# A change to a kernel

A Trainium2 kernel in Tile. Each change is traced through the code before it is run; then its result is given, and at the end why.

## The inputs

From the reference program:

~~~python
D_MODEL = 1024
BATCH = 1
SEQ = 512
DEPTH = 2
GRID_W = 64
CTX_LEN = 256
NORM_EPS = 1e-6
ROPE_THETA = 10000.0
RET_HEADS = 4
RET_DK = 128
RET_DV = 256
RET_CHUNK = 128
SWA_HEADS = 16
SWA_KV_HEADS = 2
SWA_HD = 64
WINDOW = 128
GA_HEADS = 8
GA_KV_HEADS = 2
GA_HD = 128
Q_BLOCK = 128
N_EXPERTS = 16
N_GROUPS = 4
EXPERTS_PER_GROUP = N_EXPERTS // N_GROUPS
TOP_K = 2
D_EXPERT = 512
MOE_BLOCK = 128
RET_QK = RET_HEADS * RET_DK
RET_V = RET_HEADS * RET_DV
SWA_Q = SWA_HEADS * SWA_HD
SWA_KV = SWA_KV_HEADS * SWA_HD
GA_Q = GA_HEADS * GA_HD
GA_KV = GA_KV_HEADS * GA_HD
SPLITS = (RET_QK, RET_QK, RET_V, RET_V, SWA_Q, SWA_KV, SWA_KV, GA_Q, GA_KV, GA_KV, D_MODEL, D_MODEL, D_MODEL)
D_IN = 2 * RET_QK + 2 * RET_V + SWA_Q + 2 * SWA_KV + GA_Q + 2 * GA_KV + 3 * D_MODEL
kernel_name = 'hybrid_retention_swa_gqa_moe_dit'
_drawn_inputs = setup_inputs
def setup_inputs(seed: int = 0) -> dict:
    key = jax.random.key(seed)
    ks = jax.random.split(key, 24)
    f32 = jnp.float32
    nrm = jax.random.normal
    def w(k, shape, fan_in, scale=1.0):
        return nrm(k, shape, f32) * (scale * fan_in ** -0.5)
    def gain(k, shape):
        return 1.0 + 0.02 * nrm(k, shape, f32)
    decay0 = jnp.log(2.0 ** (5.0 + jnp.arange(RET_HEADS, dtype=f32)) - 1.0)
    return {
        'x': nrm(ks[0], (BATCH, SEQ, D_MODEL), f32),
        'c': nrm(ks[1], (BATCH, D_MODEL), f32),
        'ctx': nrm(ks[2], (BATCH, CTX_LEN, D_MODEL), f32),
        'c_ctx': nrm(ks[3], (D_MODEL,), f32),
        'w_mod': w(ks[4], (DEPTH, D_MODEL, 6 * D_MODEL), D_MODEL, 0.5),
        'b_mod': 0.01 * nrm(ks[5], (DEPTH, 6 * D_MODEL), f32),
        'g_norm1': gain(ks[6], (DEPTH, D_MODEL)),
        'g_norm2': gain(ks[7], (DEPTH, D_MODEL)),
        'w_in': w(ks[8], (DEPTH, D_MODEL, D_IN), D_MODEL),
        'ret_decay_logit': decay0 + 0.1 * nrm(ks[9], (DEPTH, 2, RET_HEADS), f32),
        'swa_sink': 0.5 * nrm(ks[10], (DEPTH, SWA_HEADS), f32),
        'g_qnorm': gain(ks[11], (DEPTH, GA_HD)),
        'g_knorm': gain(ks[12], (DEPTH, GA_HD)),
        'w_br_ret': w(ks[13], (DEPTH, RET_V, D_MODEL), RET_V),
        'w_br_swa': w(ks[14], (DEPTH, SWA_Q, D_MODEL), SWA_Q),
        'w_br_ga': w(ks[15], (DEPTH, GA_Q, D_MODEL), GA_Q),
        'w_out': w(ks[16], (DEPTH, D_MODEL, D_MODEL), D_MODEL),
        'w_router': w(ks[17], (D_MODEL, N_EXPERTS), D_MODEL),
        'b_router': 0.01 * nrm(ks[18], (N_EXPERTS,), f32),
        'w_gate': w(ks[19], (DEPTH, N_EXPERTS, D_MODEL, D_EXPERT), D_MODEL),
        'w_up': w(ks[20], (DEPTH, N_EXPERTS, D_MODEL, D_EXPERT), D_MODEL),
        'w_down': w(ks[21], (DEPTH, N_EXPERTS, D_EXPERT, D_MODEL), D_EXPERT),
        'g_final': gain(ks[22], (D_MODEL,)),
    }
def setup_inputs(seed=0):
    import zlib
    import numpy as np
    out = dict(_drawn_inputs(seed))
    spreads = {}
    factors = {'g_norm1': 2.807, 'swa_sink': 64.0, 'g_qnorm': 5.292, 'g_knorm': 8.0, 'g_final': 7.955}
    for name, (base, spread) in spreads.items():
        noise = np.random.default_rng([zlib.crc32(name.encode()), seed]).standard_normal(out[name].shape)
        drawn = base * np.exp(spread * noise) if base else spread * noise
        out[name] = __import__('jax').numpy.asarray(drawn.astype(out[name].dtype))
    for name, factor in factors.items():
        out[name] = (out[name] * factor).astype(out[name].dtype)
    return out
~~~

## The kernel

This version passes the check below. Parts that the changes do not touch are left out, as marked.

~~~python
import math
from contextlib import ExitStack
import concourse.bass as bass
import concourse.tile as tile
from concourse import mybir
from concourse._compat import with_exitstack
F32 = mybir.dt.float32
F32R = mybir.dt.float32r
BF16 = mybir.dt.bfloat16
I32 = mybir.dt.int32
AF = mybir.ActivationFunctionType
OP = mybir.AluOpType
AX = mybir.AxisListType
D = 1024
NIMG, NCTX = 4, 2
NE = 16
EPS = 1e-6
BIG = 1 << 20
RAWB = 4
# ... lines 20 to 26 stand in the diff
    def __init__(self):
        self.raw = self.h = self.l = self.raw_pool = self.part_pool = None
class Weights:
    def __init__(self, nc, specs):
        self.nc, self.specs = nc, specs
        self.loaded = self.made = self.taken = 0
        self.chunks = {}
        self.live = {}
        self.limit = self.stop = len(specs)
        self.owed = None
    def set_pools(self, phase, raw, parts, next_raw, next_parts):
        self.phase = phase
        self.pools = {"raw": raw, "parts": parts, "next_raw": next_raw, "next_parts": next_parts}
        self.load()
    def _room(self, what, i, n):
        kind, phase = self.specs[i][1:]
        for p, tag, cap in self.pools[what if phase == self.phase else "next_" + what]:
            if self.live.get(id(p), 0) + n <= cap:
                self.live[id(p)] = self.live.get(id(p), 0) + n
                return p, tag
        return None
    def load(self):
        while self.loaded < min(self.limit, len(self.specs)):
            i = self.loaded
            ap, kind, phase = self.specs[i]
            if callable(ap):
                ap = ap()
                if ap is None:
                    return
            at = self._room("raw", i, 1)
            if at is None:
                return
            c = self.chunks[i] = Chunk()
            c.raw_pool = at[0]
            c.raw = at[0].tile([128, 1024], F32, tag=at[1], name=f"raw{i}")
            self.nc.sync.dma_start(c.raw, ap)
            self.loaded += 1
    def make(self):
        i = self.made
        if i >= min(self.stop, len(self.specs)):
            return False
        self.load()
        if i >= self.loaded:
            return False
        kind = self.specs[i][1]
        c = self.chunks[i]
        if kind != "raw":
            at = self._room("parts", i, 2)
            if at is None:
                return False
            c.part_pool = at[0]
            c.h = at[0].tile([128, 1024], F32R, tag=at[1], name=f"wh{i}")
            c.l = at[0].tile([128, 1024], F32R, tag=at[1], name=f"wl{i}")
            self.nc.scalar.copy(c.h, c.raw)
            self.low()
            self.owed = c, kind
        self.made += 1
        return True
    def low(self):
        if self.owed:
            c, kind = self.owed
            self.owed = None
            self.nc.vector.tensor_tensor(c.l, c.raw, c.h.bitcast(F32), op=OP.subtract)
            if kind == "split":
                self.free_raw(c)
    def pump(self, n=1, ahead=64):
        for _ in range(n):
# ... lines 94 to 96 left out
    def get(self):
# ... lines 98 to 102 left out
        if self.owed and self.owed[0] is c:
# ... lines 104 to 109 left out
    def free(self, c):
        if c.part_pool is None:
# ... lines 112 to 115 left out
def tile_dit(ctx, tc, a, out):
# ... lines 117 to 119 left out
    const = ctx.enter_context(tc.tile_pool(name="const", bufs=1))
    raw_p = ctx.enter_context(tc.tile_pool(name="raw", bufs=RAWB))
    pool0 = ctx.enter_context(tc.tile_pool(name="pool0", bufs=PG0))
    dram = ctx.enter_context(tc.tile_pool(name="dram", bufs=1, space=bass.MemoryType.DRAM))
    psum = ctx.enter_context(tc.tile_pool(name="psum", bufs=2, space=PSUM))
# ... lines 125 to 130 left out
    def small(shape, dtype, name, bufs=1):
        return const.tile(shape, dtype, tag=name, name=name, bufs=bufs)
# ... lines 133 to 140 left out
    def split(h, l, src):
        nc.scalar.copy(h, src)
        nc.vector.tensor_tensor(l, src, h.bitcast(F32), op=OP.subtract)
    BLK = ["A0", "A1", "S0", "S1", "R0", "R1", "R2", "R3", "U0", "U1", "Gr0", "Gr1", "Gs0", "Gs1", "Ga0", "Ga1"]
    WIN = {b: i for i, b in enumerate(["AK"] + BLK)}
    modd = {l: dram.tile([2, 6, D], F32, name=f"modd{l}") for l in range(2)}
# ... lines 147 to 152 left out
    xa = {l: dram.tile([6, 128, D], F32, name=f"xa{l}") for l in range(2)}
    xb = {0: dram.tile([6, 128, D], F32, name="xb0")}
    h2d = {l: dram.tile([(6 - 2 * l) * 128, D], F32, name=f"h2d{l}") for l in range(2)}
    yd = {l: dram.tile([2 * (6 - 2 * l) * 128, D], F32, name=f"yd{l}") for l in range(2)}
    tabd = {l: dram.tile([768 * NE, 4], I32, name=f"tabd{l}") for l in range(2)}
# ... lines 158 to 164 left out
    def moe_plan(l):
        seq = [("G", 0)]
        for s in range(NE):
            seq.append(("U", s))
            both = [("G", s + 1), ("D", s)] if s + 1 < NE else [("D", s)]
# ... lines 170 to 176 left out
        total, slots = 4 * len(mod_blocks(l)), 3 * nm * 2
# ... lines 178 to 186 left out
    def w_of(l, what, e, c):
        w = a[{"G": "w_gate", "U": "w_up", "D": "w_down"}[what]][l]
        return w[e, c] if isinstance(e, int) else w[bass.ds(e, 1), c].rearrange("o p n -> (o p) n")
    def w_src(l, what, s, c):
        if fixed(l, s) is not None:
# ... lines 192 to 196 left out
    for kind, l, b in plan:
        how, ph = "split", 2 * l
        if kind == "br":
# ... lines 200 to 202 left out
            for m in range(6 if l == 0 else 4):
                specs.append((o_src(l, b, m), how, ph))
                for n in range(2):
                    if m == 0:
                        specs += [(a["w_br"][l, b, n][c], how, ph) for c in range(4)]
                    for _ in range(share.pop(0)):
# ... lines 209 to 225 left out
    def layer_rows(l):
# ... lines 227 to 243 left out
        nc.vector.tensor_tensor(sp[:, 1, :], sink, sinkr[:, :, 0].bitcast(F32), op=OP.subtract)
# ... lines 245 to 281 left out
    wr = small([128, 8, NE], F32, "wr")
    br = small([128, NE], F32, "br")
# ... lines 284 to 293 left out
    nc.vector.tensor_tensor(scT[:, :, 32:34], sc0, scT[:, :, 0:2].bitcast(F32), op=OP.subtract)
# ... lines 295 to 301 left out
    def late_consts():
        for t, n in ((c128, "c128"), (s128, "s128"), (c64, "c64"), (s64, "s64"), (wr, "w_router")):
            nc.sync.dma_start(t, a[n])
        nc.sync.dma_start(br, bc(a["b_router"], NE))
# ... lines 306 to 332 left out
    def mod_gen(l, n, pool, tag):
        v, half = divmod(n, 2)
        def two(name):
            t = pool.tile([2, 1024], F32, tag=tag, name=f"{name}{l}_{n}")
# ... lines 337 to 359 left out
        def fin():
# ... lines 361 to 364 left out
            if g is not None:
# ... lines 366 to 380 left out
    def mod_row(pool, tag, l, j, v, name):
        t = pool.tile([128, D], F32, tag=tag, name=name)
        nc.sync.dma_start(t, bc(modd[l][j, v, :], D))
        return t
    def rstd_of(ss, n, cnt, four=1.0):
        r = small([128, 8], F32, "rstd", bufs=4)
# ... lines 387 to 389 left out
    def row_rstd(x, scratch):
        ss = small([128, 8], F32, "ss", bufs=4)
        nc.scalar.activation(scratch, x, AF.Square, accum_out=ss[:, 0:1])
        return rstd_of(ss[:, 0:1], D, 1)
    def norm_mod(x, h, G, SH, r=None):
        r = row_rstd(x, h) if r is None else r
        nc.vector.scalar_tensor_tensor(h, x, r[:, 0:1], G, op0=OP.mult, op1=OP.mult)
        if SH is not None:
# ... lines 398 to 406 left out
    def dense_block(nm, ms, stat, evac, n=512, cols=None, before=None, when=2):
# ... lines 408 to 419 left out
        for i, u in order:
            m = ms[i]
            if u == 0:
                if before:
                    before(i, m)
                acc[i] = acc_tile(f"ps{nm}_{m}")
# ... lines 426 to 451 left out
    def wide_block(nm, ms, evac, before, more):
        xc = ws.get()
        chunks = []
        for i, m in enumerate(ms):
# ... lines 456 to 459 left out
            for n in range(2):
                ps = acc_tile(f"ps{nm}_{m}{n}")
# ... lines 462 to 481 left out
                yield from more()
# ... lines 483 to 501 left out
    def mixer(l):
        att = ExitStack()
        kv = att.enter_context(tc.tile_pool(name=f"kv{l}", bufs=5))
        pp = att.enter_context(tc.tile_pool(name=f"pp{l}", bufs=6))
        ot = att.enter_context(tc.tile_pool(name=f"ot{l}", bufs=4))
        hp = att.enter_context(tc.tile_pool(name=f"hp{l}", bufs=HP))
# ... lines 508 to 514 left out
        def n1_load(m):
# ... lines 516 to 518 left out
            t = [p.tile([128, D], F32, tag="kv" if p is kv else "ot", name=f"n1{l}{m}{i}") for i, p in enumerate(pick)]
# ... lines 520 to 543 left out
        def n1_put(m):
# ... lines 545 to 547 left out
            ps = [oac_tile(f"h1t{l}_{m}{i}") for i in range(2)]
            for k in range(8):
                nc.tensor.transpose(ps[k // 4][:, k % 4 * 128:k % 4 * 128 + 128], t[:, k * 128:(k + 1) * 128], ident)
            hh = pool0.tile([128, D], F32R, tag="pg", name=f"hH{l}_{m}")
            hl = pool0.tile([128, D], F32R, tag="pg", name=f"hL{l}_{m}")
# ... lines 553 to 564 left out
            for c, f in halves:
                nc.vector.tensor_tensor(hl[:, c], f[:, c], hh[:, c].bitcast(F32), op=OP.subtract)
# ... lines 567 to 574 left out
        if l:
            ws.pump(4)
            gt2 = [[pp.tile([128, 512], F32, tag="P", name=f"gt2{j}{n}") for n in range(2)] for j in range(2)]
# ... lines 578 to 589 left out
        else:
# ... lines 591 to 594 left out
            for n, g in enumerate(gens):
                for i, _ in enumerate(g):
# ... lines 597 to 653 left out
        def head_rstd(src, nh, scr):
            ss = small([128, 8], F32, "ss", bufs=4)
# ... lines 656 to 702 left out
        def dense_gen():
            for kind, ll, b in mixer_plan(l):
# ... lines 705 to 711 left out
                elif b[0] == "R":
# ... lines 713 to 720 left out
        def pause(n):
            for _ in range(n):
                yield
        class Step:
            def __init__(self, kts, need, load, prep, score, vstat, out, pre=None, extra=0):
# ... lines 726 to 728 left out
                self.ns = self.nk + extra
                self.groups = [list(range(i, min(i + 2, len(kts)))) for i in range(0, len(kts), 2)]
                self.P = {}
                self.pend = None
            def S(self, h):
                if h == 0:
                    self.st = small([128, 4, 4], F32, "st", bufs=3)
# ... lines 736 to 738 left out
                nc.vector.reduce_max(st[:, 1, h:h + 1], s[:, 0:self.ns], axis=AX.X, negate=True)
                self.P[h] = pp.tile([128, 768], F32, tag="P", name="P")
                nc.scalar.activation(self.P[h][:, 0:self.ns], s[:, 0:self.ns], AF.Exp, bias=st[:, 1, h:h + 1],
                                     accum_out=st[:, 2, h:h + 1])
            def N(self, h):
                st = self.st
                nc.vector.reciprocal(st[:, 3, h:h + 1], st[:, 2, h:h + 1])
                nc.vector.tensor_scalar(self.P[h][:, 0:self.nk], self.P[h][:, 0:self.nk], st[:, 3, h:h + 1], None,
                                        op0=OP.mult)
            def stage(self, j):
# ... lines 749 to 754 left out
                if j < ng:
                    pt = att_tile("pt")
                    for h in range(4):
                        for gi, i in enumerate(self.groups[j]):
                            nc.tensor.transpose(pt[:, gi * 512 + h * 128:gi * 512 + (h + 1) * 128],
                                                self.P[h][:, i * 128:(i + 1) * 128], ident)
                if self.pend is not None:
# ... lines 762 to 767 left out
                if j < ng:
# ... lines 769 to 773 left out
                    for gi, (i, ph, pl) in enumerate(self.pend):
                        nc.vector.tensor_tensor(pl, pt[:, gi * 512:gi * 512 + 512], ph.bitcast(F32), op=OP.subtract)
# ... lines 776 to 833 left out
        def swa_pre():
# ... lines 835 to 846 left out
            for m in range(0, 6, 2):
# ... lines 848 to 854 left out
                for g in range(2):
# ... lines 856 to 859 left out
                    for o in range(2):
                        nc.vector.scalar_tensor_tensor(kT[g][o * 64:(o + 1) * 64, 1, c], src, 0.125,
                                                       here.bitcast(F32), op0=OP.mult, op1=OP.subtract)
# ... lines 863 to 867 left out
        def swa_step(g, qt, quad):
# ... lines 869 to 877 left out
            def prep():
# ... lines 879 to 885 left out
                for x in range(2):
# ... lines 887 to 889 left out
                    nc.vector.tensor_tensor(qs[ol:oh, :, x, :], pv4[lo:hi], qs[lo:hi, :, x, :].bitcast(F32),
                                            op=OP.subtract)
                qsh[g, qt] = qs
            def score(h, s):
# ... lines 894 to 912 left out
                lastb = {c0 // 512: i for i, (c0, _, _, _) in enumerate(ops)}
# ... lines 914 to 985 left out
        def ret_gen():
            ksc = 128.0 ** -0.5
            tl = {}
            def ld(h, m):
# ... lines 990 to 992 left out
                nc.sync.dma_start(t[:, c0:512], nat[l, f"R{h}"][m, :, c0:512])
                tl[h, m] = t
            def finish(h, qts, o):
# ... lines 996 to 1002 left out
                ss = small([128, 8], F32, "ss", bufs=4)
# ... lines 1004 to 1026 left out
            for h in range(4):
                blk = f"R{h}"
                ds = kv.tile([128, 1408], F32, tag="kv", name=f"rds{l}{h}")
                di = pp.tile([128, 704], F32, tag="P", name="rdi")
                d2 = pp.tile([128, 704], F32, tag="P", name="rd2")
# ... lines 1032 to 1069 left out
                for grp in range(2 if ctx_q else 1):
# ... lines 1071 to 1078 left out
                    for ki, kt in enumerate(kts + [None]):
                        nxt = None
                        if kt is not None:
# ... lines 1082 to 1096 left out
                        if pend is not None:
# ... lines 1098 to 1105 left out
                        if kt is not None:
                            yield 1500
                    if (grp == 1 or not ctx_q) and h < 3:
                        yield from need(*[(f"R{h + 1}", m) for m in range(6)])
# ... lines 1110 to 1131 left out
    def merge(l):
        late = ExitStack()
        ex = late.enter_context(tc.tile_pool(name=f"ex{l}", bufs=EX[l]))
        st = ExitStack()
        bo = st.enter_context(tc.tile_pool(name=f"bo{l}", bufs=PG1))
        rt = st.enter_context(tc.tile_pool(name=f"rt{l}", bufs=1))
# ... lines 1138 to 1140 left out
        ws.set_pools(2 * l, [(raw_p, "raw", RAWB)], [(pool0, "pg", PG0)], [(raw_p, "raw", RAWB), (ex, "ex", EX[l])], [])
        def page(name, dtype=F32):
            return bo.tile([128, D], dtype, tag="pg1", name=name)
        y = {m: page(f"y{l}_{m}") for m in ms}
# ... lines 1145 to 1156 left out
        at = [0]
        yT = {}
        def make_yT(m):
            ps = transpose8(y[m], f"yt{l}_{m}")
            hh = pool0.tile([128, D], F32R, tag="pg", name=f"yH{l}_{m}")
            hl = pool0.tile([128, D], F32R, tag="pg", name=f"yL{l}_{m}")
# ... lines 1163 to 1174 left out
        def more():
            for _ in range(share.pop(0)):
                yield next(mods)
        def branch_gen():
            for b in (2, 1, 0):
# ... lines 1180 to 1193 left out
                def before(i, m, b=b):
                    if b == 2 and i == 1 and l == 0:
                        rows1.append(layer_rows(1))
                    if b == 1 and i == 0:
                        R.prepare()
# ... lines 1199 to 1203 left out
                yield from wide_block(f"b{b}", ms, evac, before=before, more=more)
            assert next(mods, None) is None and not share
        R = Router(tc, nc, rt, small, l, nm, tri, ones, br, oac_tile, tabd[l])
# ... lines 1207 to 1212 left out
        def load_x(m):
            if m < nm:
                xo[m] = page(f"xo{l}_{m}")
                nc.sync.dma_start(xo[m], x_src(m))
        def second(m):
            j = 1 if m >= NIMG else 0
            h = page(f"h2_{l}_{m}")
# ... lines 1220 to 1228 left out
            ps = transpose8(h, f"h2t{l}_{m}")
            hf = page(f"h2T{l}_{m}")
# ... lines 1231 to 1233 left out
            lo = oac_tile(f"lg{l}_{m}")
            for k in range(8):
                mm(lo[:, 0:NE], hf[:, k * 128:(k + 1) * 128], wr[:, k, :], k == 0, k == 7)
            yield from R.tile(m, lo)
# ... lines 1238 to 1245 left out
        def out_phase():
            cap(PG0 - 4)
            def mod_rows(j):
                for t, v in ((gt1, 2), (g2, 4), (sh2, 3)):
                    t.append(mod_row(bo, "pg1", l, j, v, f"m{v}_{l}{j}"))
            mod_rows(0)
            load_x(0)
            load_x(1)
            ws.limit = last_out[l] + FIRST
            ws.load()
            steps = {}
            def step(m):
                if 0 <= m < nm:
                    if m not in steps:
                        steps[m] = second(m)
                    next(steps[m], None)
            chunks = []
            for m in ms:
                if m in (1, nm - 1):
                    assert ws.made == last_out[l], (ws.made, last_out[l])
                    ws.set_pools(2 * l, [(raw_p, "raw", RAWB)], [],
                                 [(raw_p, "raw", RAWB), (ex, "ex", EX[l]),
                                  (pool0, "pg", PG0 - (4 if m == 1 else 2))], [])
                at = {k: (lambda b=b: step(m - b)) for k, b in HOOKS.items()}
                if m == NIMG - 1 and nm > NIMG:
                    at[1, 6] = lambda: mod_rows(1)
                if m + 1 < nm:
                    at[YT] = lambda: make_yT(m + 1)
                XH, XL = yT[m]
                for n in range(2):
                    ps = acc_tile(f"pso_{m}{n}")
                    for k in range(8):
                        if (n, k) in at:
                            at[n, k]()
                        if k == 3:
                            run_conts()
                        if m == 0 and k % 2 == 0:
                            chunks.append(ws.get())
                        c = chunks[4 * n + k // 2]
                        wh = c.h.rearrange("p (k n) -> p k n", k=2)[:, k % 2, :]
                        wl = c.l.rearrange("p (k n) -> p k n", k=2)[:, k % 2, :]
                        mm3(ps, XH[:, k, :], XL[:, k, :], wh, wl, k == 0, k == 7)
                        if k % 2:
                            ws.pump(1)
                            if m == nm - 1:
                                ws.free(c)
                    evac_o(m, n, ps)
            ws.set_pools(2 * l, [(raw_p, "raw", RAWB)], [],
                         [(raw_p, "raw", RAWB), (ex, "ex", EX[l]), (pool0, "pg", PG0)], [])
            last = nm - 1
            for m in (last, last - 1, last, last - 1, last, last - 2, last, last - 1, last, last):
                step(m)
            for m in ms:
                assert next(steps[m], 0) == 0, m
        drive(branch_gen(), [2500])
        out_phase()
        R.finish()
        st.close()
        return R, late, ex
    def moe(l, R, late, ex):
        nm = 6 if l == 0 else 4
        T = nm * 128
        st = ExitStack()
        mw = st.enter_context(tc.tile_pool(name=f"mw{l}", bufs=MW))
# ... lines 1310 to 1317 stand in the diff
            return t
        def x_parts():
            return mx.tile([128, D], F32R, tag="xH", name="xH"), mx.tile([128, D], F32R, tag="xL", name="xL")
        def X(t):
            ps = transpose8(t, "xbt")
            hh, hl = x_parts()
            split(hh, hl, ps)
            return eight(hh), eight(hl)
        def up_mm(ps, x, h, lo, k0, first, last):
            WH = h.rearrange("p (k n) -> p k n", k=2)
            WL = lo.rearrange("p (k n) -> p k n", k=2)
            for kk in range(2):
                k = k0 + kk
                mm3(ps, x[0][:, k, :], x[1][:, k, :], WH[:, kk, :], WL[:, kk, :], first and kk == 0, last and kk == 1)
        def hidT_tile():
            return mx.tile([128, 2, 4, 128], F32R, tag="hidT", name="hidT", bufs=2 if PAIRS[l] else 1)
        def yo_tile():
            return mx.tile([128, D], F32, tag="yo", name="yo", bufs=YO[l])
        def gs_tile():
            return mx.tile([128, 512], F32, tag="gs", name="gs")
        def hidden_T(hid):
            tp = oac_tile("hidt")
            for k in range(4):
                nc.tensor.transpose(tp[:, k * 128:(k + 1) * 128], hid[:, k * 128:(k + 1) * 128], ident)
            hp2 = hidT_tile()
            split(hp2[:, 0].rearrange("p k t -> p (k t)"), hp2[:, 1].rearrange("p k t -> p (k t)"), tp)
            return hp2
        def down_mm(ps, hT_, h, lo, k):
            for n in range(2):
                c = slice(n * 512, (n + 1) * 512)
                mm3(ps[:, c], hT_[:, 0, k, :], hT_[:, 1, k, :], h[:, c], lo[:, c], k == 0, k == 3)
        if PAIRS[l]:
            srec = mx.tile([128, NS, 4], I32, tag="srec", name="srec", bufs=1)
            prec = mx.tile([128, 4, 4], I32, tag="prec", name="prec", bufs=1)
        gt2row = None
        if l == 1:
            gt2row = mx.tile([128, D], F32, tag="gt2", name="gt2row", bufs=1)
            nc.sync.dma_start(gt2row, bc(modd[1][0, 5, :], D))
        def finish_block(ps, r):
            yo = yo_tile()
            w = r[:, 2:3].bitcast(F32)
            if l == 0:
                nc.scalar.activation(yo, ps, AF.Copy, scale=w)
            else:
                nc.vector.scalar_tensor_tensor(yo, ps, w, gt2row, op0=OP.mult, op1=OP.mult)
            nc.gpsimd.indirect_dma_start(
                out=yd[l], out_offset=bass.IndirectOffsetOnAxis(ap=r[:, 1:2], axis=0),
                in_=yo, in_offset=None, bounds_check=2 * T - 1, oob_is_err=False)
        def used(ch):
            ws.pump(2, LEAD)
            ws.free(ch)
        def silu(gp, gs=None):
            gs = gs_tile() if gs is None else gs
            nc.scalar.activation(gs, gp, AF.Silu)
            return gs
        def late_block(j):
            r = mx.tile([128, 4], I32, tag="rec2", name="rec2", bufs=1)
            at = mx.tile([128, 1], I32, tag="at2", name="at2", bufs=1)
            nc.vector.tensor_copy(at, R.at[:, bass.ds(j, 1)])
            R.record(r, at)
            e = nc.values_load(R.more_e[0:1, bass.ds(j, 1)], engines=[mybir.EngineType.SP], min_val=0, max_val=NE - 1)
            w = [[mw.tile([128, 1024], dt, tag="mw", name=f"w2{i}{n}") for n, dt in enumerate((F32, F32R, F32R))]
                 for i in range(LB)]
            def part(what, i):
                raw, h, lo = w[i % LB]
# ... lines 1383 to 1389 stand in the diff
            gs2 = silu(g)
            nc.vector.tensor_tensor(gs2, gs2, u, op=OP.mult)
            h2 = hidden_T(gs2)
            yp2 = att_tile("yp2")
# ... lines 1394 to 1401 stand in the diff
            r = place(l, s)
            return [srec[:, r, :]] + ([prec[:, r, :]] if s in PAIRS[l] else [])
        recs = [rec_of(s) for s in range(NE)]
        queue = [r for rr in recs for r in rr]
        xg = []
# ... lines 1407 to 1413 stand in the diff
            for s in range(AHEAD, NE):
                slot_e[l, s] = nc.values_load(R.order[0:1, place(l, s):place(l, s) + 1],
                                              engines=[mybir.EngineType.SP], min_val=0, max_val=NE - 1)
            ws.load()
        ws.pump(LEAD, LEAD)
        xs = {0: [X(xg.pop(0))]}
        next_gather()
        if PAIRS[l]:
            for r in range(len(PAIRS[l])):
                R.record(prec[:, r, :], R.pat[:, r:r + 1])
        def gate(s, c0, c1, ps):
            for c in range(c0, c1):
                ch = ws.get()
                for i, x in enumerate(xs[s]):
                    up_mm(ps[i], x, ch.h, ch.l, 2 * c, c == 0, c == 3)
                used(ch)
        def products(s, name):
            return [acc_tile(name)] + ([oac_tile(name + "2")] if len(recs[s]) == 2 else [])
        gp = products(0, "g")
        gate(0, 0, 4, gp)
        gs = [silu(g) for g in gp]
        if PAIRS[l]:
            R.sort_records(srec, gs_tile())
        for s in range(NE):
            nx = s + 1 < NE
            pair = len(recs[s]) == 2
            if nx and not pair:
                xs[s + 1] = [X(xg.pop(0))]
                next_gather()
            up = products(s, "u")
# ... lines 1444 to 1458 stand in the diff
                hT_ = [hidden_T(h) for h in gs]
                if nx:
                    gate(s + 1, HIDAT, 4, gp)
                    gs = [silu(g) for g in gp]
            yp = [att_tile("yps") for _ in recs[s]]
            for k in range(4):
                ch = ws.get()
                for y, h in zip(yp, hT_):
                    down_mm(y, h, ch.h, ch.l, k)
                used(ch)
            ws.low()
            for y, r in zip(yp, recs[s]):
                finish_block(y, r)
            if pair and nx:
                gp = products(s + 1, "g")
                gate(s + 1, 0, 4, gp)
                gs = [silu(g) for g in gp]
            xs.pop(s)
        st.close()
        late.close()
    for l in range(2):
        ws.set_pools(2 * l, *mixer_pools)
        mixer(l)
        moe(l, *merge(l))
    def page(name):
        return pool0.tile([128, D], F32, tag="pg", name=name)
    gf = page("gf")
    nc.sync.dma_start(gf, bc(a["g_final"], D))
    xt, y0, y1, rs = {}, {}, {}, {}
    for m in range(NIMG):
        xt[m] = page(f"cx{m}")
        nc.sync.dma_start(xt[m], xa[1][m])
    for m in range(NIMG):
        y0[m], y1[m] = page(f"cy{m}"), page(f"cz{m}")
        nc.sync.dma_start(y0[m], yd[1][m * 128:(m + 1) * 128, :])
        nc.sync.dma_start(y1[m], yd[1][512 + m * 128:512 + (m + 1) * 128, :])
    def last(m):
        nc.vector.scalar_tensor_tensor(xt[m], xt[m], rs[m][:, 0:1], gf, op0=OP.mult, op1=OP.mult)
        nc.sync.dma_start(out[0, m * 128:(m + 1) * 128, :], xt[m])
    for m in range(NIMG):
        nc.vector.tensor_tensor(xt[m], xt[m], y0[m], op=OP.add)
        nc.vector.tensor_tensor(xt[m], xt[m], y1[m], op=OP.add)
        rs[m] = row_rstd(xt[m], y0[m])
        if m:
            last(m - 1)
    last(NIMG - 1)
QUANTUM = {0: 2000, 1: 2150}
QRET = {0: 2000, 1: 2150}
# ... lines 1507 to 1513 stand in the diff
ST0 = 0
HIDAT = 2
YT = (0, 2)
HOOKS = {(0, 0): 1, (0, 1): 2, (0, 4): 1, (0, 5): 3, (1, 0): 2, (1, 3): 1}
LEAD = 3
FIRST = 22
NEXT = 28
def fixed(l, s):
    if not PAIRS[l]:
        return s
    return NS + s if s < AHEAD else None
def place(l, s):
    if s in PAIRS[l]:
        return PAIRS[l].index(s)
    rest = [i for i in range(AHEAD, NE) if i not in PAIRS[l]]
    return len(PAIRS[l]) + rest.index(s)
class Router:
    def __init__(self, tc, nc, rt, small, l, nt, tri, ones, br, oac_tile, tabd):
        self.tc, self.nc, self.rt, self.l, self.nt = tc, nc, rt, l, nt
        self.tri, self.ones, self.br = tri, ones, br
        self.oac_tile, self.tabd = oac_tile, tabd
        self.rec = small([128, NE, 4], I32, "rec")
        self.order = small([128, NS], I32, "order")
        self.orderf = small([128, NS], F32, "orderf")
        self.pat = small([128, 4], I32, "pat")
        self.eidx = small([128, NE], F32, "eidx")
        self.more_e = small([128, SLOTS], I32, "more_e")
        self.nmore = small([128, 1], I32, "nmore")
        self.at = small([128, SLOTS], I32, "more_at")
        self.spacer = small([1, 1], F32, "spacer")
        self.scat = []
    def prepare(self):
        nc, nt, rt, l = self.nc, self.nt, self.rt, self.l
        T = nt * 128
        self.recs = rt.tile([128, 6, 2, 4], I32, name=f"recs{l}")
        nc.vector.memset(self.recs, 0)
        nc.gpsimd.iota(self.recs[:, 0:nt, :, 0], pattern=[[128, nt], [0, 2]], base=0, channel_multiplier=1)
        nc.gpsimd.iota(self.recs[:, 0:nt, :, 1], pattern=[[128, nt], [T, 2]], base=0, channel_multiplier=1)
        nc.gpsimd.iota(self.eidx, pattern=[[1, NE]], base=0, channel_multiplier=0,
                       allow_small_or_imprecise_dtypes=True)
        self.before = rt.tile([128, 4, 4], F32, name=f"before{l}")
        nc.gpsimd.iota(self.before, pattern=[[1, 4], [-1, 4]], base=0, channel_multiplier=0,
                       allow_small_or_imprecise_dtypes=True)
        nc.vector.tensor_scalar(self.before, self.before, 0.0, None, op0=OP.is_gt)
        self.bw = rt.tile([128, 10, NE], F32, name=f"bw{l}")
        self.sl = rt.tile([128, 2, SLOTS, NE], F32, name=f"sl{l}")
        if PAIRS[l]:
            self.so = rt.tile([128, NS, NS], F32, name=f"so{l}")
        self.slot = rt.tile([128, SLOTS], F32, name=f"slot{l}")
        self.rows = rt.tile([128, SLOTS], F32, name=f"rows{l}")
        nc.gpsimd.iota(self.slot, pattern=[[1, SLOTS]], base=0, channel_multiplier=0,
                       allow_small_or_imprecise_dtypes=True)
        nc.gpsimd.iota(self.rows, pattern=[[128 * NE, SLOTS]], base=128 * NE, channel_multiplier=NE,
                       allow_small_or_imprecise_dtypes=True)
        ini = rt.tile([128, 96, 4], I32, name=f"ini{l}")
        nc.vector.memset(ini, 0)
        nc.vector.memset(ini[:, :, 1], BIG)
        nc.sync.dma_start(self.tabd.rearrange("(p r) f -> p r f", p=128), ini)
        self.cum = rt.tile([128, 7, NE], BF16, name=f"cum{l}")
        self.cumf = rt.tile([128, 7, NE], F32, name=f"cumf{l}")
# ... lines 1574 to 1576 left out
    def ranks(self, out, b, ng, n, tmp):
# ... lines 1578 to 1586 left out
        nc.vector.reduce_sum(out, t0, axis=AX.X)
    def tile(self, m, lo):
        nc, rt, l = self.nc, self.rt, self.l
        tt = nc.vector.tensor_tensor
        stt = nc.vector.scalar_tensor_tensor
        w = rt.tile([128, 16, NE], F32, tag="rw", name=f"rw{l}_{m}", bufs=2)
        s = w[:, 0, :]
        nc.scalar.activation(s, lo[:, 0:NE], AF.Sigmoid)
# ... lines 1595 to 1603 left out
        stt(top, rk, 2.0, b4, op0=OP.is_lt, op1=OP.mult)
        gs = w[:, 12, 0:4]
        nc.vector.reduce_sum(gs, top, axis=AX.X)
        gr = w[:, 12, 4:8]
        self.ranks(gr[:, None, :], gs[:, None, :], 1, 4, (t0[:, 0:1], t1[:, 0:1]))
# ... lines 1609 to 1612 left out
        for j in range(2):
            stt(M[:, j, :].rearrange("p (g e) -> p g e", e=4), rk, float(j), sel16, op0=OP.is_equal, op1=OP.mult)
        bb = rt.tile([128, NE], BF16, tag="bb", name=f"bb{l}_{m}", bufs=2)
        tt(bb, M[:, 0, :], M[:, 1, :], op=OP.add)
        tt(self.cumf[:, m + 1, :], self.cumf[:, m, :], bb, op=OP.add)
        nc.vector.tensor_copy(self.cum[:, m + 1, :], self.cumf[:, m + 1, :])
        two = [128, 2, NE]
        tt(w[:, 2:4, :], M, s[:, None, :].to_broadcast(two), op=OP.mult)
        ww = w[:, 15, 0:4]
        nc.vector.reduce_sum(ww[:, 0:2], w[:, 2:4, :], axis=AX.X)
        tt(ww[:, 2:3], ww[:, 0:1], ww[:, 1:2], op=OP.add)
        nc.vector.reciprocal(ww[:, 3:4], ww[:, 2:3])
        wd = self.recs[:, m, :, 2:3].bitcast(F32)
        nc.vector.tensor_scalar(wd[:, :, 0], ww[:, 0:2], ww[:, 3:4], None, op0=OP.mult)
        yield
        ps = self.oac_tile(f"rk{l}_{m}")
        nc.tensor.matmul(ps[:, 0:NE], self.tri, bb, start=True, stop=False)
        nc.tensor.matmul(ps[:, 0:NE], self.ones, self.cum[:, m, :], start=False, stop=True)
        row = w[:, 4, :]
        stt(row, ps[:, 0:NE], float(NE), self.eidx, op0=OP.mult, op1=OP.add)
        tt(w[:, 6:8, :], M, row[:, None, :].to_broadcast(two), op=OP.mult)
        nc.vector.reduce_sum(w[:, 15, 4:6], w[:, 6:8, :], axis=AX.X)
        nc.vector.tensor_copy(self.idx[:, m, :], w[:, 15, 4:6])
        for j in range(2):
            nc.gpsimd.memset(self.spacer, 0.0)
            st = nc.gpsimd.indirect_dma_start(
                out=self.tabd, out_offset=bass.IndirectOffsetOnAxis(ap=self.idx[:, m, j:j + 1], axis=0),
                in_=self.recs[:, m, j, :], in_offset=None)
            for o in self.scat:
                self.tc.declare_no_dep(st.ins, o.ins, reason="each record has a row of its own")
            self.scat.append(st)
        yield
    def finish(self):
        nc, nt = self.nc, self.nt
        ps = self.oac_tile(f"cnt{self.l}")
        nc.tensor.matmul(ps[:, 0:NE], self.ones, self.cum[:, nt, :], start=True, stop=True)
        nc.scalar.dma_start(self.rec.rearrange("p e f -> p (e f)"),
                            self.tabd.rearrange("(s e) f -> s (e f)", e=NE)[0:128, :])
        self.blocks(ps[:, 0:NE])
    def record(self, out, at):
        self.nc.gpsimd.indirect_dma_start(
            out=out, out_offset=None, in_=self.tabd,
            in_offset=bass.IndirectOffsetOnAxis(ap=at, axis=0))
    def running(self, a, b, n):
        nc = self.nc
        d = 1
        while d < n:
            nc.vector.tensor_tensor(b[:, d:n], a[:, d:n], a[:, 0:n - d], op=OP.add)
            nc.vector.tensor_copy(b[:, 0:d], a[:, 0:d])
            a, b = b, a
            d *= 2
        return a
    def blocks(self, count):
        nc = self.nc
        tt, ts, stt = nc.vector.tensor_tensor, nc.vector.tensor_scalar, nc.vector.scalar_tensor_tensor
        w, sl, slot, rows = self.bw, self.sl, self.slot, self.rows
        P = len(PAIRS[self.l])
        extra, taken = w[:, 0], w[:, 1]
# ... lines 1671 to 1679 stand in the diff
            tt(rank, self.eidx[:, 0:NS], c, op=OP.subtract)
            ts(rank, rank, c[:, NS - 1:NS], None, op0=OP.add)
            stt(t, c, -1.0, rank, op0=OP.add, op1=OP.subtract)
            tt(t, t, more, op=OP.mult)
            tt(rank, rank, t, op=OP.add)
            nc.vector.memset(taken, 0.0)
            stt(taken[:, 0:NS], rank, float(P), more, op0=OP.is_lt, op1=OP.mult)
            tt(extra, extra, taken, op=OP.subtract)
            shape = [128, NS, NS]
            m = self.so
            places = self.eidx[:, 0:NS, None].to_broadcast(shape)
            experts = self.eidx[:, None, 0:NS].to_broadcast(shape)
            tt(m, rank[:, None, :].to_broadcast(shape), places, op=OP.is_equal)
            tt(m, m, experts, op=OP.mult)
            nc.vector.reduce_sum(self.orderf, m, axis=AX.X)
            nc.vector.tensor_copy(self.order, self.orderf)
            ts(self.pat[:, 0:P], self.orderf[:, 0:P], rows[:, 0:1], None, op0=OP.add)
        a = self.running(w[:, 0], w[:, 7], NE)
        shape = [128, SLOTS, NE]
        m, c = sl[:, 0], sl[:, 1]
        total = a[:, None, :].to_broadcast(shape)
        tt(m, total, slot[:, :, None].to_broadcast(shape), op=OP.is_le)
        tt(c, total, m, op=OP.mult)
        e, k = w[:, 8, 0:SLOTS], w[:, 9, 0:SLOTS]
        nc.vector.reduce_sum(e, m, axis=AX.X)
        nc.vector.reduce_max(k, c, axis=AX.X)
        ts(e, e, float(NE - 1), None, op0=OP.min)
        stt(k, k, -128.0 * NE, rows, op0=OP.mult, op1=OP.add)
        tt(k, k, e, op=OP.add)
        if P:
            tt(m, self.eidx[:, None, :].to_broadcast(shape), e[:, :, None].to_broadcast(shape), op=OP.is_equal)
            tt(m, m, taken[:, None, :].to_broadcast(shape), op=OP.mult)
            b = w[:, 5, 0:SLOTS]
            nc.vector.reduce_sum(b, m, axis=AX.X)
# ... lines 1714 to 1720 stand in the diff
        n = NS * NS
        shape = [128, NS, NS]
        one = scratch[:, 0:n].rearrange("p (r e) -> p r e", r=NS)
        t = scratch[:, n:2 * n].rearrange("p (r e) -> p r e", r=NS)
        f = scratch[:, 2 * n:2 * n + NS]
        tt(one, self.orderf[:, :, None].to_broadcast(shape), self.eidx[:, None, 0:NS].to_broadcast(shape),
           op=OP.is_equal)
        for i in range(3):
            src = self.rec[:, 0:NS, i]
            if i == 2:
                src = self.rec[:, :, 2:3].bitcast(F32)[:, 0:NS, 0]
            tt(t, one, src[:, None, :].to_broadcast(shape), op=OP.mult)
            if i == 2:
                nc.vector.reduce_sum(srec[:, :, 2:3].bitcast(F32)[:, :, 0], t, axis=AX.X)
            else:
                nc.vector.reduce_sum(f, t, axis=AX.X)
                nc.vector.tensor_copy(srec[:, :, i], f)
def _layout(np, inputs):
    f = lambda n: np.asarray(inputs[n])
    def chunked(w):
        w = w.reshape(w.shape[:-1] + (w.shape[-1] // 1024, 1024))
        return np.moveaxis(w, -2, -3)
    r = {}
    r["x"] = f("x")[0]
    r["ctx"] = f("ctx")[0]
    r["cc"] = np.stack([f("c")[0], f("c_ctx")], 0).reshape(2, 8, 128).transpose(2, 1, 0)
    r["w_mod"] = f("w_mod").reshape(2, 8, 128, 12, 512).transpose(0, 3, 2, 1, 4).reshape(2, 12, 128, 4096)
    r["w_mod"] = chunked(r["w_mod"])
    r["b_mod"] = f("b_mod")
    r["g_norm1"], r["g_norm2"] = f("g_norm1"), f("g_norm2")
    start, widths = {}, [("q_r", 512), ("k_r", 512), ("v_r", 1024), ("u_r", 1024), ("q_s", 1024), ("k_s", 128),
                         ("v_s", 128), ("q_a", 1024), ("k_a", 256), ("v_a", 256), ("a_r", 1024), ("a_s", 1024),
                         ("a_a", 1024)]
    at = 0
    for n, w in widths:
        start[n] = at
        at += w
    win = f("w_in")
    col = lambda n, c0, c1: list(range(start[n] + c0, start[n] + c1))
    blocks = [col("k_a", 0, 128) + col("v_a", 0, 128) + col("k_a", 128, 256) + col("v_a", 128, 256)]
    for n in ("q_a", "q_s"):
        blocks += [col(n, 0, 512), col(n, 512, 1024)]
    for h in range(4):
        blocks.append(col("q_r", h * 128, h * 128 + 128) + col("k_r", h * 128, h * 128 + 128)
                      + col("v_r", h * 256, h * 256 + 256))
    for n in ("u_r", "a_r", "a_s", "a_a"):
        blocks += [col(n, 0, 512), col(n, 512, 1024)]
    r["w_in"] = np.stack([win[:, :, b].reshape(2, 8, 128, 512).transpose(0, 2, 1, 3).reshape(2, 128, 4096)
                          for b in blocks], 1)
    sk = col("k_s", 0, 128) + col("v_s", 0, 128)
    r["w_sk"] = win[:, :, sk].reshape(2, 8, 128, 256).transpose(0, 2, 1, 3).reshape(2, 128, 2048)
    ret, swa, ga = f("w_br_ret"), f("w_br_swa"), f("w_br_ga")
    rows = []
    for g in range(2):
        for quad in range(2):
            for j in range(2):
# ... lines 1777 to 1828 left out
~~~

## The check

Each version is built for the chip and then run in the instruction-level simulator with its race detector on. The run must end, and the outputs must be finite and agree with the reference within bounds. A version can fail by a data race, a semaphore race, a deadlock, NaN or inf, wrong values, a read of memory that it has not written, or a refusal by the build. The simulator fills memory that was never written with NaN and refuses most reads of bytes that still belong to an earlier tile. Tile gives a tile its slot at its first write; tiles of one tag take their slots in the order in which the code first writes them, while other ready work may be reordered; a deadlock over slots is found when the kernel is built.

## Change 1, to the kernel above

~~~diff
--- before.py
+++ after.py
@@ -20,7 +20,7 @@
 PG0 = 22
 PG1 = 14
 MW = 8
-EX = {0: 5, 1: 5}
+EX = {0: 3, 1: 5}
 LB = 2
 RING = 10
 class Chunk:
@@ -1310,8 +1310,8 @@
         mx = st.enter_context(tc.tile_pool(name=f"mx{l}", bufs=2))
         ws.set_pools(2 * l + 1, [(raw_p, "raw", RAWB), (pool0, "pg", PG0), (ex, "ex", EX[l])], [(mw, "mw", MW)],
                      [(raw_p, "raw", RAWB)], [(pool0, "pg", RING)])
-        def gather(r):
-            t = mx.tile([128, D], F32, tag="xg", name="xg", bufs=1)
+        def gather(r, t=None):
+            t = mx.tile([128, D], F32, tag="xg", name="xg", bufs=XG[l]) if t is None else t
             nc.gpsimd.indirect_dma_start(
                 out=t, out_offset=None, in_=h2d[l],
                 in_offset=bass.IndirectOffsetOnAxis(ap=r[:, 0:1], axis=0))
@@ -1383,7 +1383,7 @@
                 nc.sync.dma_start(raw, w_of(l, what, e, i % 4))
                 split(h, lo, raw)
                 return h, lo
-            x2 = X(gather(r))
+            x2 = X(gather(r, yo_tile()))
             g, u = acc_tile("g2"), acc_tile("u2")
             for i in range(8):
                 up_mm(g if i < 4 else u, x2, *part("GU"[i // 4], i), 2 * (i % 4), i % 4 == 0, i % 4 == 3)
@@ -1394,8 +1394,6 @@
             for k in range(4):
                 down_mm(yp2, h2, *part("D", 8 + k), k)
             finish_block(yp2, r)
-        with tc.For_i(0, nc.values_load(R.nmore[0:1, 0:1], min_val=0, max_val=SLOTS)) as j:
-            late_block(j)
         def rec_of(s):
             if fixed(l, s) is not None:
                 return [R.rec[:, fixed(l, s), :]]
@@ -1407,7 +1405,10 @@
         def next_gather():
             if queue:
                 xg.append(gather(queue.pop(0)))
-        next_gather()
+        for _ in range(XG[l]):
+            next_gather()
+        with tc.For_i(0, nc.values_load(R.nmore[0:1, 0:1], min_val=0, max_val=SLOTS)) as j:
+            late_block(j)
         ws.limit = len(ws.specs)
         ws.load()
         if PAIRS[l]:
@@ -1444,15 +1445,15 @@
             gate(s, 0, 4, up)
             for h, u in zip(gs, up):
                 nc.vector.tensor_tensor(h, h, u, op=OP.mult)
+            if pair:
+                hT_ = [hidden_T(h) for h in gs]
             if nx and pair:
                 xs[s + 1] = [X(xg.pop(0))]
                 next_gather()
             elif nx and len(recs[s + 1]) == 2:
                 xs[s + 1].append(X(xg.pop(0)))
                 next_gather()
-            if pair:
-                hT_ = [hidden_T(h) for h in gs]
-            else:
+            if not pair:
                 if nx:
                     gp = products(s + 1, "g")
                     gate(s + 1, 0, HIDAT, gp)
@@ -1507,7 +1508,8 @@
 HP = 13
 PAIRS = {0: (6, 9, 12), 1: ()}
 AHEAD = 3
-YO = {0: 1, 1: 1}
+YO = {0: 2, 1: 1}
+XG = {0: 2, 1: 1}
 NS = NE - AHEAD
 SLOTS = 12
 SKEW = 0
@@ -1671,9 +1673,16 @@
         ts(extra, count, 128.0, None, op0=OP.is_gt)
         for b in range(2, self.nt):
             stt(extra, count, float(128 * b), extra, op0=OP.is_gt, op1=OP.add)
+        n = w[:, 5, 0:2]
+        nc.vector.reduce_sum(n[:, 0:1], extra, axis=AX.X)
         if P:
             more, t = w[:, 2, 0:NS], w[:, 5, 0:NS]
             ts(more, extra[:, 0:NS], 1.0, None, op0=OP.min)
+            nc.vector.reduce_sum(n[:, 1:2], more, axis=AX.X)
+            stt(n[:, 0:1], n[:, 1:2], float(P), n[:, 0:1], op0=OP.min, op1=OP.subtract)
+            ts(n[:, 0:1], n[:, 0:1], -1.0, None, op0=OP.mult)
+        nc.vector.tensor_copy(self.nmore, n[:, 0:1])
+        if P:
             nc.vector.tensor_copy(w[:, 3, 0:NS], more)
             c = self.running(w[:, 3], w[:, 4], NS)[:, 0:NS]
             rank = w[:, 6, 0:NS]
@@ -1714,7 +1723,6 @@
             stt(k, b, 128.0 * NE, k, op0=OP.mult, op1=OP.add)
         nc.vector.tensor_copy(self.at, k)
         nc.vector.tensor_copy(self.more_e, e)
-        nc.vector.tensor_copy(self.nmore, a[:, NE - 1:NE])
     def sort_records(self, srec, scratch):
         nc = self.nc
         tt = nc.vector.tensor_tensor
~~~

### Trace

1. The hunks, in order.
 - `EX[0]` 5→3: pool `ex0`, tag "ex", pages of 4 KiB per partition.
 - `gather(r, t=None)`: tag "xg" gets `XG[l]` slots, or the caller passes a tile.
 - `late_block` gathers into `yo_tile()`, tag "yo".
 - The `For_i` over `R.nmore` moves below the first gathers, of which there are now `XG[l]`.
 - For a paired slot, `hidden_T` moves ahead of the next `X`.
 - `YO[0]` 1→2; new `XG = {0: 2, 1: 1}`.
 - `blocks`: `nmore` comes from `w[:, 5, 0:2]` before the ranking, not from `a[:, NE-1:NE]`.

2. Space. In layer 0, `ex0` loses 2 x 4096 bytes per partition. "xg" gains 4096 and "yo" gains 4096. The sum while `mx0` is open is 8192 − 8192 = 0. During `merge(0)` `ex0` is only smaller. Layer 1 keeps all its counts.

3. Can fewer `ex0` slots starve the weights? `ws.limit = last_out[l] + FIRST` lets 22 chunks of the next phase load. From m = 1 the caps are raw_p 4, ex 3 and pool0 22 − 4 = 18, 25 in all. `_room` counts against cap 3 because both pool lists use `EX[l]`, so counter and pool agree. If `_room` returns None, `load` simply returns and retries later. In `moe`, 4 + 22 + 3 = 29 raws can be live, and each split chunk's raw is given back by `free_raw` in `low`. The asserts on `ws.made == last_out[l]` concern chunks of the earlier phase, whose raw pool is raw_p. No starvation follows.

4. Which records do the early gathers use? In layer 0, `fixed(0, s)` gives NS + s = 13, 14, 15 for s = 0, 1, 2. `recs[0]` and `recs[1]` are `R.rec[:, 13, :]` and `R.rec[:, 14, :]`, filled by `nc.scalar.dma_start(self.rec...)` in `R.finish`. Neither needs `srec`. After `X(xg.pop(0))` the third gather uses `recs[2]`, still `R.rec`. The first `srec` row is gathered inside s = 0, one place earlier than before. Is it written by then? `R.sort_records(srec, gs_tile())` is issued above `for s in range(NE)`, so its columns precede that read. `prec` is recorded even earlier. In layer 1 `XG` is 1 and every record is `R.rec`.

5. Slots of "xg" in layer 0. Gathers 0 and 1 fill both. `X` reads 0, then gather 2 takes its slot; at s = 0 `X` reads 1, then gather 3 follows. Every later gather comes after a pop, so the list never holds more than two. At s = 5, `X` makes the first half of slot 6, then after `gate(5, ...)` the second half. At s = 6, one `X` makes slot 7. At the end `if queue:` stops the gathers and the remaining entries are popped. Each writer waits only on an `X` written earlier; no cycle.

6. Late loop against live "xg" tiles. With both "xg" slots held across the loop, a loop gather under that tag would block forever. `gather(r, yo_tile())` avoids the tag: same shape [128, D], same F32, in SBUF, so the SWDGE gather and the transposes stay legal. In layer 1 there is one "yo" slot. The gather writes it, `X` reads it through transposes, then `finish_block` takes a second tile of the tag. That tile needs the first released, and the first's last reader is the transposes, far earlier than `finish_block`. The next trip's gather needs the scatter to have read yo, which waits on nothing later. In layer 0 the two tiles occupy two slots.

7. Other loop tiles. "mw" uses LB x 3 = 6 of 8; the first `ws.pump(LEAD, LEAD)` is after the loop and the out phase gave empty next parts, so none is held. xH/xL are empty at entry since `xs = {0: ...}` is later. The two prefetch DMAs write tiles that the loop does not touch, and only read `h2d`; Tile supplies the waits for their later readers. `yd` scatters before and after the loop remain ordinary tracked writes.

8. `nmore`. `extra` counts blocks beyond the first per expert. `n0` = sum(extra), `n1` = sum(more) over the 13 sortable experts. The `stt` gives min(n1, 3) − n0, and the `ts` by −1 gives n0 − min(n1, 3). Formerly it was the sum after `extra − taken`. For an expert with `more` = 1, `c − 1 − rank` is added times more, so rank = c − 1: 0, 1, 2, and so on. `taken` therefore marks exactly min(n1, 3) of them. For example n0 = 5, n1 = 4 gives 2 either way. In layer 1 n0 alone is the final running total. Small integers are exact in fp32.

9. Aliases there. `n` lies in row 5, and `t` is also row 5. `nc.vector.tensor_copy(self.nmore, n[:, 0:1])` is written before `stt(t, c, ...)`, and Tile tracks the write after read. Row 5 is written by `reduce_sum` before each read: column 0 at once, column 1 inside `if P`. `extra` and `more` are complete then. All operands are SBUF, full partitions. The same-engine read-after-write, which the Trainium skill's VectorE page says DRAIN does not protect, gets Tile's semaphores.

10. `hidden_T` moved. At s = 6 two "hidT" tiles are needed with bufs 2. The slot used at s = 5 was last read by that slot's `down_mm`, earlier in order. `gs` has been multiplied by `up` before the transposes, so `up`'s PSUM tiles have their last reader earlier too. The xH/xL slots taken by the next `X` are those of slot 6, already read by `gate(6, 0, 4, up)`. The definition of `oac_tile` is left out, but no use is added, only two adjacent groups exchanged. `hT_` for an unpaired slot is still set in `if not pair:`.

11. Weighing. No certain fault appeared. The riskiest new access is the loop's gather into "yo" with a single slot in layer 1, closed by `x2 = X(gather(r, yo_tile()))` finishing its reads before `finish_block` asks for the slot; next is the early `srec` gather, closed by `R.sort_records` standing before the loop over s. The remaining doubt is pending SWDGE gathers across the loop's semaphore handling, which Tile is to manage. The forecast is a pass.

Verdict before the run: it passes the check (chance of passing: 85 in 100).

### Result

The version passed the check.

## Why change 1 passed

A near version deadlocked:

~~~text
DeadlockException: Deadlock detected!
Tile xg_12640 (needed by I-12606, BassTileLoopBlock from kernel.py::1410) is waiting for a slot of tag 'xg' (without tag= or offset=, a tile's tag is its name) of pool 'mx0' (bufs=2); all of that tag's slots are held by xg_12584, xg_12588.
If the tiles on a line above must be live at the same time, raise bufs= for their tag or give some of them another tag.
  line 1834, in kernel: nc, feeds = build(_layout(_np, inputs))
  line 1828, in build: with _tile.TileContext(nc) as tc:
~~~

From that version to this one:

~~~diff
--- before.py
+++ after.py
@@ -1311,6 +1311,6 @@
         ws.set_pools(2 * l + 1, [(raw_p, "raw", RAWB), (pool0, "pg", PG0), (ex, "ex", EX[l])], [(mw, "mw", MW)],
                      [(raw_p, "raw", RAWB)], [(pool0, "pg", RING)])
-        def gather(r):
-            t = mx.tile([128, D], F32, tag="xg", name="xg", bufs=XG[l])
+        def gather(r, t=None):
+            t = mx.tile([128, D], F32, tag="xg", name="xg", bufs=XG[l]) if t is None else t
             nc.gpsimd.indirect_dma_start(
                 out=t, out_offset=None, in_=h2d[l],
@@ -1384,5 +1384,5 @@
                 split(h, lo, raw)
                 return h, lo
-            x2 = X(gather(r))
+            x2 = X(gather(r, yo_tile()))
             g, u = acc_tile("g2"), acc_tile("u2")
             for i in range(8):
~~~

The easiest place to break was the late loop, which now stands below the first gathers. In layer 0 `for _ in range(XG[l]): next_gather()` writes two "xg" tiles and keeps them in the list `xg`. Their readers, `X(xg.pop(0))`, are written only after the `For_i`. A tile keeps its slot until its last reader, so both slots stay held across the loop.

In the near version the loop body ran `X(gather(r))`, which asks for a third tile of that tag. The message shows this: the tile needed by the `BassTileLoopBlock` waits for a slot of tag 'xg' with bufs=2, while two earlier tiles hold both. The loop cannot begin until a slot is free, and the readers that would free one come after it.

The line that keeps this version right is `x2 = X(gather(r, yo_tile()))` together with `if t is None else t`: no "xg" tile is asked for inside the loop. In tag "yo" no tile is live on entry, and the gathered tile's last reader, the transposes in `X`, precedes `finish_block`'s own `yo_tile()`, so even layer 1's single slot suffices. The rule comes from the message and the stated slot behaviour of Tile.

The trace in hindsight. The forecast was right. Step 6 decided it: it named the block under tag "xg" that the near version then met, and the line that avoids it. One phrase of step 7 is false: no scatter into the layer's `yd` stands before the loop, since `finish_block` is called only inside the loop and after it; the step's conclusion is unaffected. Recounted: the layer 0 space change is 2 x 4096 bytes out and 2 x 4096 in; the loop's "mw" use is 2 x 3 = 6 of 8; `nmore` 5 − 3 = 2 by either formula. Step 10 left `oac_tile` unseen and said so. Step 7's and step 11's reliance on Tile for gathers pending across the loop is settled by the pass for the simulator only; a chip run is not run.

To carry over. When a loop block is moved below prefetches, list the tiles still held across it by readers written after it, and check that the loop body asks for no slot of a tag which those tiles fill.
